# A change to a kernel

A Trainium2 kernel in raw Bass. Each change is traced through the code before it is run; then its result is given, and at the end why.

## The inputs

From the reference program:

~~~python
D_MODEL = 1024
BATCH = 1
SEQ = 512
DEPTH = 2
DEC_BATCH = 8
DEC_SEQ = 8
PAST_LEN = 256
PAGE_SIZE = 128
N_HEADS_A = 8
HEAD_DIM_A = 64
WIDTH_A = N_HEADS_A * HEAD_DIM_A
Q_BLOCK = 128
WIDTH_B = 512
N_BLOCKS_B = 8
BLOCK_B = WIDTH_B // N_BLOCKS_B
CONV_B = 4
LRU_C = 8.0
WIDTH_C = 512
CONV_C = 3
N_BRANCH = 3
FFN_HIDDEN = 2816
RMS_EPS = 1e-6
IN_SIZES = (WIDTH_A, WIDTH_A, WIDTH_A, N_HEADS_A, WIDTH_B, WIDTH_B, WIDTH_C, WIDTH_C, WIDTH_C, N_BRANCH * D_MODEL)
N_IN = 3 * WIDTH_A + N_HEADS_A + 2 * WIDTH_B + 3 * WIDTH_C + N_BRANCH * D_MODEL
N_MIX = WIDTH_A + WIDTH_B + WIDTH_C
kernel_name = 'fox_rglru_shortconv_macaron_step'
~~~

The reference program's inputs, by name, type and shape:

~~~text
x_prompt: float32 [1, 512, 1024]
x_sample: float32 [8, 8, 1024]
cache_k: float32 [20, 2, 128, 8, 64]
cache_v: float32 [20, 2, 128, 8, 64]
cache_logf: float32 [20, 2, 128, 8]
state_lru_h: float32 [8, 2, 512]
state_lru_conv: float32 [8, 2, 3, 512]
state_sc_conv: float32 [8, 2, 2, 512]
page_table: int32 [8, 2]
ffn1_norm: float32 [2, 1024]
ffn1_w_in: float32 [2, 1024, 5632]
ffn1_w_out: float32 [2, 2816, 1024]
mix_norm: float32 [2, 1024]
w_in: float32 [2, 1024, 7176]
b_forget: float32 [2, 8]
q_norm: float32 [2, 64]
k_norm: float32 [2, 64]
lru_conv_w: float32 [2, 4, 512]
lru_conv_b: float32 [2, 512]
lru_wa: float32 [2, 8, 64, 64]
lru_ba: float32 [2, 512]
lru_wx: float32 [2, 8, 64, 64]
lru_bx: float32 [2, 512]
lru_lambda: float32 [2, 512]
sc_conv_w: float32 [2, 3, 512]
w_branch: float32 [2, 1536, 1024]
w_out: float32 [2, 1024, 1024]
ffn2_norm: float32 [2, 1024]
ffn2_w_in: float32 [2, 1024, 5632]
ffn2_w_out: float32 [2, 2816, 1024]
~~~

## The kernel

This version passes the check below. Parts that the changes do not touch are left out, as marked.

~~~python
from contextlib import ExitStack
import concourse.bass as bass
import numpy as np
from concourse import mybir
F32 = mybir.dt.float32
F32R = mybir.dt.float32r
BF16 = mybir.dt.bfloat16
I32 = mybir.dt.int32
ALU = mybir.AluOpType
ACT = mybir.ActivationFunctionType
AX = mybir.AxisListType
P = 128
D = 1024
KD = D // P
DEPTH = 2
SEQ = 512
QB = SEQ // P
SB, ST = 8, 8
NS = SB * ST
N = SEQ + NS
HF = N // 2
H, HD = 8, 64
PAIRS = H // 2
WID = 512
FFN = 2816
EPS = 1e-6
PAGE = 128
NPG = 2
PAST = NPG * PAGE
N_IN = 3 * WID + H + 2 * WID + 3 * WID + 3 * D
COL_Q, COL_K, COL_V, COL_F = 0, WID, 2 * WID, 3 * WID
COL_BX = COL_F + H
COL_BY, COL_SB, COL_SC, COL_SX, COL_G = (COL_BX + WID * n for n in range(1, 6))
CONV_B, CONV_C = 4, 3
HB_, HC_ = CONV_B - 1, CONV_C - 1
STEP_B, STEP_C = HB_ + ST, HC_ + ST
UB, UC = HB_ + SEQ + SB * STEP_B, HC_ + SEQ + SB * STEP_C
XB, XCW = UB - HB_, UC - HC_
SB0, SC0 = HB_ + SEQ, HC_ + SEQ
R_CW, R_CB, R_BA, R_BX, R_LAM, R_SW, R_H0, R_CS, R_SS, NR = 0, 4, 5, 6, 7, 8, 11, 19, 43, 59
O_HP, O_CP, O_SP, O_HS, O_CS, O_SS, NO = 0, 1, 4, 6, 14, 38, 54
C_ID, C_ONE, C_BONE, C_IND, C_MREP, C_REP, C_SEL, C_M12 = 0, 128, 256, 384, 896, 960, 1088, 1104
C_KEEP = 1106
C_MD, C_MS = C_KEEP, C_KEEP + P
NCONST = C_KEEP + 2 * P
NEG = -1e30
F_W = 2 * H
X_LOADS, IN_LOADS = 3, 21
class Stage:
    def __init__(self, plan, steps, units, tiles):
        assert steps == 1 or (units % 2 == 0 and tiles % 4 == 0)
        self.steps, self.units, self.tiles = steps, units, tiles
        self.first_unit, self.first_tile = plan["units"], plan["tiles"]
        plan["units"] += steps * units
        plan["tiles"] += steps * tiles
        self.plan = plan
    def slot(self, k):
        return (self.first_tile + k) % 4
    def turn(self, k, layer, step=0):
        whole = self.plan["layer_tiles"] // 4
        return layer * whole + step * (self.tiles // 4) + (self.plan["before"] + self.first_tile + k) // 4
    def unit(self, k, layer, step=0):
        return layer * self.plan["layer_units"] + step * self.units + self.first_unit + k
    def unit_slot(self, k):
        return (self.first_unit + k) % 2
AHEAD = 3
PRE_TILES = 12
def make_plan():
    plan = {"units": 0, "tiles": 0, "before": PRE_TILES, "layer_tiles": 0, "layer_units": 0}
    s = {}
    def ffn(name):
        s[name + "norm"] = Stage(plan, 1, 0, 1)
        s[name] = []
        for pairs in (4, 4, 3):
            s[name].append((Stage(plan, pairs, 2, 4), Stage(plan, 2, 2, 4), 2 * pairs))
    ffn("ffn1")
    s["mixnorm"] = Stage(plan, 1, 0, 1)
    s["fv"] = Stage(plan, 1, 2, 8)
    s["pair"] = Stage(plan, PAIRS, 4, 24)
    s["state"] = Stage(plan, 1, 0, 1)
    s["merge"] = Stage(plan, 4, 6, 12)
    s["out"] = Stage(plan, 2, 2, 4)
    ffn("ffn2")
    plan["tiles_used"] = plan["tiles"]
    plan["tiles"] += -plan["tiles"] % 4
    plan["layer_tiles"], plan["layer_units"] = plan["tiles"], plan["units"]
    assert plan["units"] % 2 == 0
    return s, plan
def sequences(buf, first, step, at, n):
    return buf[:, first:first + SB * step].rearrange("p (s c) -> p s c", c=step)[:, :, at:at + n]
def one_each(buf, at):
    return buf[:, SB0:SB0 + SB * STEP_B].rearrange("p (s c) -> p s c", c=STEP_B)[:, :, at]
def build(nc, t_in, t_out):
    S, plan = make_plan()
    with ExitStack() as ctx:
        ctx.enter_context(nc.allow_non_contiguous_dma(reason="one value per partition: forget biases"))
        def sem(name):
            return ctx.enter_context(nc.semaphore(name))
        def sb(name, shape, dt=F32, where=ctx):
            return where.enter_context(nc.sbuf_tensor(name, shape, dt))
        ps = [ctx.enter_context(nc.psum_tensor(f"ps{i}", [P, 2, 512], F32)) for i in range(4)]
# ... lines 102 to 104 left out
        wraw = sb("wraw", [P, 2, KD * 256])
        whi = sb("whi", [P, 2, KD * P], F32R)
        wlo = sb("wlo", [P, 2, KD * P], F32R)
# ... lines 108 to 125 left out
        small = sb("small", [P, 64])
        tmp = [sb(f"tmp{i}", [P, UB + 1]) for i in range(7)]
        ident = const[:, C_ID:C_ID + P]
        ones = const[:, C_ONE:C_ONE + P]
        bones = const[:, C_BONE:C_BONE + P]
        with ExitStack() as m:
            ah = sb("ah", [P, 8, N], F32R, m)
            al = sb("al", [P, 8, N], F32R, m)
        with ExitStack() as m:
            xin = sb("xin", [P, 5, D], F32, m)
            rows = sb("rows", [NR, DEPTH, WID], F32, m)
            rowsg = sb("rowsg", [26, DEPTH, P], F32, m)
            cmask = sb("cmask", [P, 2 * P], F32, m)
            spt = [sb(f"spt{i}", [P, DEPTH, 4], F32, m) for i in range(5)]
        with ExitStack() as m:
            yout = sb("yout", [P, 5, D], F32, m)
        with ExitStack() as m:
            o = sb("o", [P, 12, N], F32, m)
            with ExitStack() as m2:
# ... lines 145 to 153 left out
                ck = sb("ck", [96, SEQ], BF16, m2)
                cq = [sb(f"cq{i}", [96, SEQ], BF16, m2) for i in range(2)]
                rhss = sb("rhss", [P, 3 * P], F32, m2)
                lhss = sb("lhss", [P, P], F32, m2)
                qeo = [sb(f"qeo{i}", [P, P], F32, m2) for i in range(2)]
                cs = sb("cs", [P, PAST + ST], F32, m2)
                lfp = sb("lfp", [P, NPG, 2 * NS], F32, m2)
                lf = sb("lf", [F_W, N], F32, m2)
                vp = sb("vp", [P, 5, P], F32, m2)
                vtok = sb("vtok", [P, 5, WID], F32, m2)
                kout = sb("kout", [P, 5, P], F32, m2)
                lfo = sb("lfo", [P, 5, H], F32, m2)
                fcol = sb("fcol", [P, NO], F32, m2)
                fout = sb("fout", [P, 4, NO], F32, m2)
                prow = sb("prow", [P, NR], F32, m2)
            with ExitStack() as m2:
                sb("over_kv", [P, SB * NPG * P + SEQ], F32, m2)
                vhi = sb("vhi", [P, 2, KD * P], F32R, m2)
                vlo = sb("vlo", [P, 2, KD * P], F32R, m2)
            with ExitStack() as m2:
                oh = sb("oh", [P, 12, N], F32R, m2)
                merged = sb("merged", [P, KD, N], F32, m2)
# ... lines 176 to 183 left out
        unit_loaded = [sem(f"unit_loaded{i}") for i in range(2)]
        hi_ready, lo_ready = sem("hi_ready"), sem("lo_ready")
        filled = [sem(f"filled{i}") for i in range(4)]
        freed = [sem(f"freed{i}") for i in range(4)]
        consts_ready = sem("consts_ready")
        pre_done = sem("pre_done")
        sq_ready, sq_added = sem("sq_ready"), sem("sq_added")
        rstd_ready, hh_ready, h_ready = sem("rstd_ready"), sem("hh_ready"), sem("h_ready")
        by_ready, gelu_ready, gate_ready = sem("by_ready"), sem("gelu_ready"), sem("gate_ready")
        silu_ready, a_ready = sem("silu_ready"), sem("a_ready")
        wf_loaded, wf_hi, wf_ready = sem("wf_loaded"), sem("wf_hi"), sem("wf_ready")
        lfp_loaded, lfp_ready = sem("lfp_loaded"), sem("lfp_ready")
        absz_ready, expz_ready, logf_ready = sem("absz_ready"), sem("expz_ready"), sem("logf_ready")
        v_stored, k_stored, lf_stored, f_stored = sem("v_stored"), sem("k_stored"), sem("lf_stored"), sem("f_stored")
        sample_pv, sample_rows = sem("sample_pv"), sem("sample_rows")
        kv_loaded, wab_loaded = sem("kv_loaded"), sem("wab_loaded")
        qk_squared, qk_ready = sem("qk_squared"), sem("qk_ready")
# ... lines 201 to 208 left out
        def wait_apart(eng, what, value):
            if not isinstance(value, int):
                value = eng.snap(value)
                eng.compute_val(value)
            eng.wait_ge(pre_done, 1)
            eng.wait_ge(what, value)
        def cols(k):
            return ps[k][:, :, 0:HF]
        def chunk(buf, at):
            return buf[:, bass.ds(at, 1), :].rearrange("p a n -> p (a n)")
        def norm_gain(L, at):
            return gains[:, bass.ds(L, 1), bass.ds(at, 1)].rearrange("p l n -> p (l n)")
        LOGIT_ORDER = ((0, 2, 3, 1), (1, 0, 2, 3))
        def logits(e, qb):
            pr = S["pair"]
            if qb == 1:
                return ps[pr.slot(10)][:, e, 0:2 * P]
            own = ps[pr.slot((9, 11)[e])]
            return own[:, 1, :] if qb == 3 else own[:, 0, 0:P] if qb == 0 else own[:, 0, P:4 * P]
        def two(ap):
            return ap.rearrange("p (b n) -> p b n", b=2)
        def raw_tile(u, j, rowwise=False):
            if rowwise:
                return wraw[:, u, j * 4 * P:(j + 1) * 4 * P].rearrange("p (k c) -> p k c", c=P)
            return wraw[:, u, :].rearrange("p (k c) -> p k c", c=256)[:, :, j * P:(j + 1) * P]
        def split_tile(buf, j, rowwise=False):
            n = 4 if rowwise else KD
            return buf[:, j, 0:n * P].rearrange("p (k c) -> p k c", c=P)
        def ahead(st, k):
            k2 = k + 2
            rowwise = st is S["pair"] and k2 in (6, 7)
            return k2 // 2, k2 % 2, rowwise
        block = ctx.enter_context(nc.Block())
        @block.sync
        def _(sp):
            sp.dma_start(const[:, :], t_in["const_table"][:, 0:C_KEEP]).then_inc(x_loaded, 16)
            sp.dma_start(xin[:, 0:4, :], t_in["x_prompt"].rearrange("a (b p) d -> p (a b) d", p=P)).then_inc(x_loaded, 16)
            sp.dma_start(xin[0:NS, 4, :], t_in["x_sample"].rearrange("s t d -> (s t) d")).then_inc(x_loaded, 16)
            for n, name in enumerate(("ffn1_norm", "mix_norm", "ffn2_norm")):
                sp.dma_start(rowsg[8 * n:8 * n + 8, :, :], t_in[name].rearrange("l (k p) -> k l p", p=P)).then_inc(in_loaded, 16)
# ... lines 249 to 274 left out
            def ffn(name, L):
                w1, w2 = name + "_w_in", name + "_w_out"
                done = 0
                for st_in, st_out, kc in S[name]:
                    with sp.Fori(0, st_in.steps) as i:
                        load(st_in, 0, L, i, (w1, 0, KD, i * 256 + done * P, 256))
                        load(st_in, 1, L, i, (w1, 0, KD, i * 256 + (done * P + FFN), 256))
                    with sp.Fori(0, 2) as i:
                        for k in range(2):
                            load(st_out, k, L, i, (w2, done, kc, i * 512 + 256 * k, 256))
                    if name == "ffn1" and done == 0:
                        past_forgets(L)
                    done += kc
# ... lines 288 to 307 left out
                    def pages_of(name):
                        for s in range(SB):
                            for g in range(NPG):
                                page = sp.value_load(pages[0:1, s * NPG + g:s * NPG + g + 1], min_val=0, max_val=t_in["cache_k"].shape[0] - 1)
                                src = t_in[name].rearrange("a l t h d -> a l t (h d)")[bass.ds(page, 1), bass.ds(L, 1), :, bass.ds(p * P, P)]
                                sp.dma_start(kv[:, s * NPG + g, :], src.rearrange("a b t n -> (a b t) n")).then_inc(kv_loaded, 16)
# ... lines 314 to 350 left out
        def _(pe):
            def wait_psum(st, k, L, i=0):
                pe.wait_ge(freed[st.slot(k)], st.turn(k, L, i))
            def wait_weights(st, w, L, i=0):
                pe.wait_ge(lo_ready, st.unit(0, L, i) * 2 + (w + 1 + AHEAD))
            def project(slot, w, chunks, rhs_hi, rhs_lo, start=True, stop=True, before=None):
                for c, k in enumerate(chunks):
                    if before is not None:
# ... lines 359 to 365 left out
            def plain(st, k, w, chunks, rhs_hi, rhs_lo, L, i=0, before=None):
                wait_weights(st, w, L, i)
                wait_psum(st, k, L, i)
                project(st.slot(k), w, chunks, rhs_hi, rhs_lo, before=before).then_inc(filled[st.slot(k)], 1)
            def norm(st, n, L):
                pe.wait_ge(sq_added, L * 24 + 8 * (n + 1))
                wait_psum(st, 0, L)
                for half in range(2):
                    last = pe.matmul(ps[st.slot(0)][:, half, 0:HF], ones, tmp[6][:, half * HF:half * HF + HF],
                                     start=True, stop=True)
                last.then_inc(filled[st.slot(0)], 1)
            def ffn(name, n, L):
                def chunk_ready(c):
                    pe.wait_ge(h_ready, L * 24 + (8 * n + c + 1))
                done = 0
                for st_in, st_out, kc in S[name]:
                    if done == 0:
                        plain(st_in, 0, 0, range(KD), hh, hl, L, 0, before=chunk_ready)
                        norm(S[name + "norm"], n, L)
                        for k in range(1, 4):
                            plain(st_in, k, k, range(KD), hh, hl, L, 0)
                    with pe.Fori(1 if done == 0 else 0, st_in.steps) as i:
                        for k in range(4):
                            plain(st_in, k, k, range(KD), hh, hl, L, i)
                    first = done
                    done += kc
                    def hidden_ready(c):
                        if c == 0:
                            pe.wait_ge(a_ready, L * 44 + (22 * (n // 2) + done - 2))
                        elif c >= kc - 2:
                            pe.wait_ge(a_ready, L * 44 + (22 * (n // 2) + first + c + 1))
                    with pe.Fori(0, 2) as i:
                        for k in range(4):
                            plain(st_out, k, k, range(kc), ah, al, L, i, before=hidden_ready if k == 0 else None)
            pe.wait_ge(x_loaded, X_LOADS * 16)
            for c in range(KD):
                if c >= 4:
# ... lines 403 to 631 left out
        def _(act):
            def wait_tile(st, k, L, i=0):
                act.wait_ge(filled[st.slot(k)], st.turn(k, L, i) + 1)
            def split_ahead(st, w, k, L, i=0, into=whi):
                if k is not None:
                    wait_tile(st, k, L, i)
                u, j, rowwise = ahead(st, w)
                base = st.first_unit + u
                slot = base % 2
                act.wait_ge(unit_loaded[slot], L * (plan["layer_units"] // 2 * 32) + i * (st.units // 2 * 32) + (base // 2 + 1) * 32)
                act.activation(split_tile(into, j, rowwise), raw_tile(slot, j, rowwise), ACT.Copy).then_inc(hi_ready, 1)
            def root(st, L):
                wait_tile(st, 0, L)
                act.activation(two(tmp[6][:, 0:N]), cols(st.slot(0)), ACT.Sqrt, bias=eps[:, 0:1]).then_inc(freed[st.slot(0)], 1)
            def update(st, q0, L, gain_row=None, gain_at=0):
                with act.Fori(0, 2) as i:
                    for k in range(4):
                        split_ahead(st, k, k, L, i)
                        if q0 is None:
                            continue
                        wait_apart(act, freed[st.slot(k)], st.turn(k, L, i) + 1)
                        if gain_row is not None:
                            act.activation(chunk(hh, i * 4 + k), chunk(x, i * 4 + k), ACT.Copy,
                                           scale=norm_gain(gain_row, i * 4 + (gain_at + k))).then_inc(hh_ready, 1)
                        wait_apart(act, sq_added, L * 24 + i * 4 + (q0 + k - 1))
                        act.activation(tmp[2 + k % 2][:, 0:N], chunk(x, i * 4 + k), ACT.Square).then_inc(sq_ready, 1)
            def ffn(name, n, L):
                root(S[name + "norm"], L)
                done = 0
                for part, (st_in, st_out, kc) in enumerate(S[name]):
                    with act.Fori(0, st_in.steps) as i:
                        for k in range(4):
                            split_ahead(st_in, k, k, L, i)
                            if k < 2:
                                act.wait_ge(freed[st_in.slot(k)], st_in.turn(k, L, i) + 1)
                                act.activation(tmp[k][:, 0:N], tmp[k][:, 0:N], ACT.Silu).then_inc(silu_ready, 1)
                    if part < 2:
                        update(st_out, None, L)
                    elif n == 0:
                        update(st_out, 8, L, L, 8)
                    else:
                        update(st_out, 24, L, L + 1)
                    done += kc
            act.wait_ge(pre_done, 1)
            for c in range(KD):
                act.wait_ge(filled[c % 4], c // 4 + 1)
                act.activation(x[:, c, 0:SEQ], ps[c % 4][:, 0, :], ACT.Copy)
                act.activation(x[:, c, SEQ:N], ps[c % 4][:, 1, 0:NS], ACT.Copy).then_inc(freed[c % 4], 1)
                act.drain()
                if c >= 2:
                    act.wait_ge(sq_added, c - 1)
                act.activation(tmp[2 + c % 2][:, 0:N], x[:, c, :], ACT.Square).then_inc(sq_ready, 1)
            act.wait_ge(filled[0], 3)
            act.activation(par_all[:, :, :], ps[0][:, :, 0:4 * NR], ACT.Copy).then_inc(freed[0], 1)
            act.wait_ge(filled[1], 3)
            act.activation(gains[:, 0:DEPTH, :].rearrange("p l n -> p (l n)"), ps[1][:, 0, 0:52], ACT.Copy).then_inc(freed[1], 1)
            for g in (10, 11):
                act.wait_ge(filled[g % 4], g // 4 + 1)
                act.activation(small[:, 60:61], ps[g % 4][:, 0, 0:1], ACT.Copy).then_inc(freed[g % 4], 1)
                act.drain()
            act.drain()
            def first_weights(j):
                act.wait_ge(unit_loaded[0], 32)
                act.activation(split_tile(whi, j), raw_tile(0, j), ACT.Copy).then_inc(hi_ready, 1)
            first_weights(0)
            for c in range(KD):
                act.activation(hh[:, c, :], x[:, c, :], ACT.Copy, scale=gains[:, 0, c:c + 1]).then_inc(hh_ready, 1)
            first_weights(1)
            act.wait_ge(pre_done, 2)
# ... lines 701 to 735 left out
                    def free(k):
                        return freed[pr.slot(k)]
# ... lines 738 to 849 left out
        def _(dve):
            def wait_tile(st, k, L, i=0):
                dve.wait_ge(filled[st.slot(k)], st.turn(k, L, i) + 1)
            def split_ahead(st, w, L, i=0, hi=whi, lo=wlo):
                u, j, rowwise = ahead(st, w)
                slot = (st.first_unit + u) % 2
                dve.wait_ge(hi_ready, st.unit(0, L, i) * 2 + (w + 3))
                dve.tensor_tensor(split_tile(lo, j, rowwise), raw_tile(slot, j, rowwise), split_tile(hi, j, rowwise).bitcast(F32),
                                  ALU.subtract).then_inc(lo_ready, 1)
            def rstd(st, L):
                dve.wait_ge(freed[st.slot(0)], st.turn(0, L) + 1)
                dve.reciprocal(tmp[6][:, 0:N], tmp[6][:, 0:N])
                return dve.drain()
            def update(st, L, half, h0=None, gain_row=None, gain_at=0):
                with dve.Fori(0, 2) as i:
                    for k in range(4):
                        wait_tile(st, k, L, i)
                        xm = chunk(x, i * 4 + k)
                        dve.scalar_tensor_tensor(out=two(xm), in0=cols(st.slot(k)), scalar=half, in1=two(xm), op0=ALU.mult, op1=ALU.add)\
                            .then_inc(freed[st.slot(k)], 1)
                        split_ahead(st, k, L, i)
                        if gain_row is not None:
                            dve.wait_ge(hh_ready, L * 24 + i * 4 + (h0 + k + 1))
                            dve.scalar_tensor_tensor(out=chunk(hl, i * 4 + k), in0=xm, scalar=norm_gain(gain_row, i * 4 + (gain_at + k)),
                                                     in1=chunk(hh, i * 4 + k).bitcast(F32), op0=ALU.mult, op1=ALU.subtract)\
                                .then_inc(h_ready, 1)
            def ffn(name, n, L):
                rstd(S[name + "norm"], L)
                done = 0
                for part, (st_in, st_out, kc) in enumerate(S[name]):
                    with dve.Fori(0, st_in.steps) as i:
                        for k in range(4):
                            wait_tile(st_in, k, L, i)
                            pf = tmp[k if k < 2 else 2 + k]
                            dve.tensor_tensor(two(pf[:, 0:N]), two(tmp[6][:, 0:N]), cols(st_in.slot(k)), ALU.mult)\
                                .then_inc(freed[st_in.slot(k)], 1)
                            if k < 2:
                                split_ahead(st_in, k, L, i)
                                continue
                            j = i * 2 + (k - 2)
                            dve.drain()
                            dve.wait_ge(silu_ready, L * 44 + i * 2 + (22 * (n // 2) + done + k - 1))
                            dve.tensor_tensor(pf[:, 0:N], pf[:, 0:N], tmp[k - 2][:, 0:N], ALU.mult)
                            dve.drain()
                            dve.tensor_copy(chunk(ah, j), pf[:, 0:N])
                            dve.drain()
                            dve.tensor_tensor(chunk(al, j), pf[:, 0:N], chunk(ah, j).bitcast(F32), ALU.subtract).then_inc(a_ready, 1)
                            split_ahead(st_in, k, L, i)
                    if part == 2:
                        update(st_out, L, 0.5, *((8, L, 8) if n == 0 else (24, L + 1)))
                    else:
                        update(st_out, L, 0.5)
                    done += kc
            def log1p(t, r, s, s2, acc, between=None):
                dve.tensor_scalar(r, t, 2.0, None, ALU.add)
                dve.drain()
                dve.reciprocal(r, r)
                dve.drain()
                dve.tensor_tensor(s, t, r, ALU.mult)
                dve.drain()
                dve.tensor_tensor(s2, s, s, ALU.mult)
                dve.drain()
                dve.tensor_scalar(acc, s2, 1.0 / 17, None, ALU.mult)
                for k in range(15, 1, -2):
                    if k == 7 and between:
                        between()
                    dve.drain()
                    dve.scalar_tensor_tensor(out=acc, in0=acc, scalar=1.0 / k, in1=s2, op0=ALU.add, op1=ALU.mult)
                dve.drain()
                dve.scalar_tensor_tensor(out=acc, in0=acc, scalar=1.0, in1=s, op0=ALU.add, op1=ALU.mult)
                dve.drain()
                dve.tensor_scalar(acc, acc, 2.0, None, ALU.mult)
                dve.drain()
# ... lines 923 to 936 left out
            def first_weights(j):
                dve.wait_ge(hi_ready, j + 1)
                dve.tensor_tensor(split_tile(wlo, j), raw_tile(0, j), split_tile(whi, j).bitcast(F32), ALU.subtract).then_inc(lo_ready, 1)
# ... lines 940 to 957 left out
            with dve.Fori(0, DEPTH) as L:
# ... lines 959 to 988 left out
                def splits():
                    split_ahead(fv, 2, L)
                    split_ahead(fv, 3, L)
# ... lines 992 to 1024 left out
                with dve.Fori(0, PAIRS) as p:
                    it = L * PAIRS + p
                    def free(k):
                        return freed[pr.slot(k)]
# ... lines 1029 to 1085 left out
                    def maximum(e, qb):
                        return dve.tensor_reduce(small[:, 32 + 4 * e + qb:33 + 4 * e + qb], logits(e, qb)[:, 0:(qb + 1) * P], AX.X, ALU.max)
                    def negated(e):
                        dve.drain()
                        dve.tensor_scalar(small[:, 4 * e:4 * e + 4], small[:, 32 + 4 * e:36 + 4 * e], -1.0, None, ALU.mult).then_inc(max_ready, 1)
# ... lines 1091 to 1138 left out
                    A, I_, R_, T_, XC_ = tmp[0], tmp[1], tmp[4], tmp[5], tmp[3]
# ... lines 1140 to 1182 left out
                with dve.Fori(0, mg.steps) as i:
                    for b in range(3):
                        for j in range(4):
# ... lines 1186 to 1194 left out
                            if b == 0:
                                dve.tensor_tensor(mt, two(tmp[j - 2][:, 0:N]), cols(mg.slot(k)), ALU.mult).then_inc(freed[mg.slot(k)], 1)
                                dve.drain()
                            else:
                                t = two(tmp[2 + j][:, 0:N])
                                dve.tensor_tensor(t, two(tmp[j - 2][:, 0:N]), cols(mg.slot(k)), ALU.mult).then_inc(freed[mg.slot(k)], 1)
                                dve.drain()
                                dve.tensor_tensor(mt, mt, t, ALU.add)
                            if b == 2:
# ... lines 1204 to 1206 left out
                                dve.drain()
                                dve.tensor_tensor(chunk(ml, c), chunk(merged, c), chunk(mh, c).bitcast(F32), ALU.subtract).then_inc(m_ready, 1)
                update(S["out"], L, 1.0, 16, L, 16)
                ffn("ffn2", 2, L)
                dve.wait_ge(f_stored, L * 96 + 96)
        @block.gpsimd
        def _(pool):
            def add_squares(base):
                for m in range(KD):
                    if m == 0:
                        wait_apart(pool, sq_ready, base + (m + 1))
                        pool.tensor_copy(tmp[6][:, 0:N], tmp[2][:, 0:N]).then_inc(sq_added, 1)
                    else:
                        pool.drain()
                        pool.wait_ge(sq_ready, base + (m + 1))
                        pool.tensor_tensor(tmp[6][:, 0:N], tmp[6][:, 0:N], tmp[2 + m % 2][:, 0:N], ALU.add).then_inc(sq_added, 1)
            add_squares(0)
            with pool.Fori(0, DEPTH) as L:
                add_squares(L * 24 + 8)
                fv, pr, st = S["fv"], S["pair"], S["state"]
                for k in (1, 2, 4, 5):
                    wait_apart(pool, freed[fv.slot(k)], fv.turn(k, L) + 1)
                dst = t_out["prompt_v"].rearrange("a l (b p) h d -> l p (a b) (h d)", p=P)[bass.ds(L, 1)]
                pool.dma_start(dst.rearrange("l p b n -> p (l b) n"), vtok[:, 0:4, :]).then_inc(v_stored, 16)
                dst = t_out["sample_v"].rearrange("s l t h d -> l s t (h d)")[bass.ds(L, 1)].rearrange("l s t n -> (l s) t n")
                pool.dma_start(dst, vtok[NS:P, 4, :]).then_inc(v_stored, 16)
                wait_apart(pool, freed[fv.slot(7)], fv.turn(7, L) + 1)
                dst = t_out["prompt_logf"].rearrange("a l (b p) h -> l p (a b) h", p=P)[bass.ds(L, 1)]
                pool.dma_start(dst.rearrange("l p b n -> p (l b) n"), lfo[:, 0:4, :]).then_inc(lf_stored, 16)
                dst = t_out["sample_logf"].rearrange("s l t h -> l s t h")[bass.ds(L, 1)].rearrange("l s t n -> (l s) t n")
                pool.dma_start(dst, lfo[NS:P, 4, :]).then_inc(lf_stored, 16)
                with pool.Fori(0, PAIRS) as p:
                    wait_apart(pool, filled[pr.slot(15)], pr.turn(15, L, p) + 1)
                    pool.tensor_copy(vp[:], vtok[:, :, bass.ds(p * P, P)]).then_inc(vp_ready, 1)
                    wait_apart(pool, freed[pr.slot(16)], pr.turn(16, L, p) + 1)
                    dst = t_out["prompt_k"].rearrange("a l (b p) h d -> l p (a b) (h d)", p=P)[bass.ds(L, 1), :, :, bass.ds(p * P, P)]
                    pool.dma_start(dst.rearrange("l p b n -> p (l b) n"), kout[:, 0:4, :]).then_inc(k_stored, 16)
                    dst = t_out["sample_k"].rearrange("s l t h d -> l s t (h d)")[bass.ds(L, 1), :, :, bass.ds(p * P, P)]
                    pool.dma_start(dst.rearrange("l s t n -> (l s) t n"), kout[NS:P, 4, :])\
                        .then_inc(k_stored, 16)
                wait_apart(pool, freed[st.slot(0)], st.turn(0, L) + 1)
                for name, r, n in (("prompt_lru_h", O_HP, 1), ("prompt_lru_conv", O_CP, HB_), ("prompt_sc_conv", O_SP, HC_),
                                   ("sample_lru_h", O_HS, SB), ("sample_lru_conv", O_CS, HB_), ("sample_sc_conv", O_SS, HC_)):
                    out = t_out[name]
                    if len(out.shape) == 3:
                        dst = out[:, bass.ds(L, 1), :].rearrange("s l n -> (s l) n")
                        pool.dma_start(dst, frow[r:r + n, :]).then_inc(f_stored, 16)
                    elif name.startswith("prompt"):
                        dst = out[:, bass.ds(L, 1), :, :].rearrange("s l r n -> (s l r) n")
                        pool.dma_start(dst, frow[r:r + n, :]).then_inc(f_stored, 16)
                    else:
                        dst = out[:, bass.ds(L, 1), :, :].rearrange("s l r n -> (s l) r n")
                        pool.dma_start(dst, frow[r:r + n * SB, :]).then_inc(f_stored, 16)
                add_squares(L * 24 + 16)
                add_squares(L * 24 + 24)
def constants():
    c = np.zeros((P, NCONST), np.float32)
    r = np.arange(P)
    c[:, C_ID:C_ID + P] = np.eye(P)
    c[:, C_ONE:C_ONE + P] = 1.0 / D
    c[:, C_BONE:C_BONE + P] = (r[:, None] // HD == r[None] // HD) / HD
    row_s, row_h = r % NS // H, r % H
    col_s, col_h, col_q = r // 16, r // ST % 2, r % ST
    for p in range(PAIRS):
        c[:, C_IND + p * P:C_IND + (p + 1) * P] = (row_s[:, None] == col_s) & (row_h[:, None] == 2 * p + col_h)
    n = np.arange(NS)
    c[:, C_MREP:C_MREP + NS] = row_s[:, None] == n // ST
    c[:H, C_REP:C_REP + P] = np.arange(H)[:, None] == r % H
    part = r % 32
    for h in range(H):
        c[:96, C_SEL + 2 * h] = (part == H + h)[:96]
        c[:96, C_SEL + 2 * h + 1] = (part == h)[:96]
    c[:96, C_M12] = -(part < H)[:96].astype(np.float32)
    c[:96, C_M12 + 1] = ((part >= H) & (part < 2 * H))[:96]
    c[:, C_MD:C_MD + P] = np.where(r[None] <= r[:, None], 0.0, NEG)
    key_s, key_t = (r - NS) // ST, (r - NS) % ST
    seen = (r[None] >= NS) & (key_s[None] == col_s[:, None]) & (key_t[None] <= col_q[:, None])
    c[:, C_MS:C_MS + P] = np.where(seen, 0.0, NEG)
    return c
_OUTS = [
# ... lines 1287 to 1292 left out
def kernel(**inputs):
# ... lines 1294 to 1300 left out
    t_in = {name[3:]: nc.dram_tensor(name, a.shape, _mybir.dt.from_np(a.dtype), kind="ExternalInput").ap()
            for name, a in arrays.items()}
    t_out = {name: nc.dram_tensor(f"out_{name}", shape, _mybir.dt.float32, kind="ExternalOutput").ap()
# ... lines 1304 to 1308 left out
~~~

## The check

Each version is built for the chip and then run in the instruction-level simulator with its race detector on. The run must end, and the outputs must be finite and agree with the reference within bounds. A version can fail by a data race, a semaphore race, a deadlock, NaN or inf, wrong values, a read of memory that it has not written, or a refusal by the build. The simulator fills memory that was never written with NaN and refuses most reads of bytes that still belong to an earlier tile.

## Change 1, to the kernel above

~~~diff
--- before.py
+++ after.py
@@ -63,6 +63,10 @@
         return layer * self.plan["layer_units"] + step * self.units + self.first_unit + k
     def unit_slot(self, k):
         return (self.first_unit + k) % 2
+M_B11, M_T1, M_T2, M_T3, M_B21, M_B22, M_T4 = range(7)
+MOVING = (M_B11, M_T1, M_T2, M_B22, M_T3, M_B21, M_T4)
+DONE_NO = {0: 1, 1: 2, 2: 3, 4: 4, 5: 5}
+COPY_NO = {2: 1, 3: 2, 4: 3, 6: 4}
 AHEAD = 3
 PRE_TILES = 12
 def make_plan():
@@ -129,8 +133,13 @@
         ones = const[:, C_ONE:C_ONE + P]
         bones = const[:, C_BONE:C_BONE + P]
         with ExitStack() as m:
-            ah = sb("ah", [P, 8, N], F32R, m)
-            al = sb("al", [P, 8, N], F32R, m)
+            ah = sb("ah", [P, 6, N], F32R, m)
+            al = sb("al", [P, 6, N], F32R, m)
+        with ExitStack() as m:
+            bh = sb("bh", [P, 7, 4, HF], F32R, m)
+            bl = sb("bl", [P, 7, 4, HF], F32R, m)
+            kept = sb("kept", [P, 4, 3, HF], F32, m)
+            wsum = sb("wsum", [P, 4, 4 * P], F32, m)
         with ExitStack() as m:
             xin = sb("xin", [P, 5, D], F32, m)
             rows = sb("rows", [NR, DEPTH, WID], F32, m)
@@ -191,6 +200,9 @@
         rstd_ready, hh_ready, h_ready = sem("rstd_ready"), sem("hh_ready"), sem("h_ready")
         by_ready, gelu_ready, gate_ready = sem("by_ready"), sem("gelu_ready"), sem("gate_ready")
         silu_ready, a_ready = sem("silu_ready"), sem("a_ready")
+        mov_raw, mov_hi, mov_ready = sem("mov_raw"), sem("mov_hi"), sem("mov_ready")
+        wsum_ready, comb_hi, comb_lo = sem("wsum_ready"), sem("comb_hi"), sem("comb_lo")
+        product_done, part_copied = sem("product_done"), sem("part_copied")
         wf_loaded, wf_hi, wf_ready = sem("wf_loaded"), sem("wf_hi"), sem("wf_ready")
         lfp_loaded, lfp_ready = sem("lfp_loaded"), sem("lfp_ready")
         absz_ready, expz_ready, logf_ready = sem("absz_ready"), sem("expz_ready"), sem("logf_ready")
@@ -234,6 +246,26 @@
         def split_tile(buf, j, rowwise=False):
             n = 4 if rowwise else KD
             return buf[:, j, 0:n * P].rearrange("p (k c) -> p k c", c=P)
+        def ring(buf, q):
+            r = q % 4
+            return buf[:, r // 2, r % 2 * 4 * P:(r % 2 + 1) * 4 * P].rearrange("p (k c) -> p k c", c=P)
+        def block_of(u, kh, mh_):
+            return wraw[:, u, :].rearrange("p (k c) -> p k c", c=256)[:, 4 * kh:4 * kh + 4, mh_ * P:mh_ * P + P]
+        def summed(j):
+            return wsum[:, j, :].rearrange("p (k c) -> p k c", c=P)
+        def weights_of(st, u, m):
+            slot = (st.first_unit + u) % 2
+            if m == 0:
+                return block_of(slot, 0, 0)
+            if m == 5:
+                return block_of(slot, 1, 0)
+            if m == 6:
+                return block_of(slot, 1, 1)
+            return summed(m - 1)
+        def scratch(u):
+            return tmp[(0, 4)[u % 2]], tmp[(1, 5)[u % 2]]
+        def part_no(n, part):
+            return 2 * (n // 2) + part
         def ahead(st, k):
             k2 = k + 2
             rowwise = st is S["pair"] and k2 in (6, 7)
@@ -374,6 +406,37 @@
                     last = pe.matmul(ps[st.slot(0)][:, half, 0:HF], ones, tmp[6][:, half * HF:half * HF + HF],
                                      start=True, stop=True)
                 last.then_inc(filled[st.slot(0)], 1)
+            def seven(st, g, L):
+                for u in range(4):
+                    i, k0 = u // 2, 2 * (u % 2)
+                    first, second = ps[st.slot(k0)], ps[st.slot(k0 + 1)]
+                    a, b, c = first[:, 0, 0:HF], first[:, 1, 0:HF], second[:, 0, 0:HF]
+                    for m, bank in enumerate((a, c, a, c, a, b, a)):
+                        q = 7 * u + m
+                        if m < 6:
+                            pe.wait_ge(comb_lo, L * 96 + (24 * g + 6 * u + m + 1))
+                        else:
+                            pe.wait_ge(lo_ready, st.unit(0, L) * 2 + (2 * u + 2 + AHEAD))
+                        if m < 2:
+                            wait_psum(st, k0 + m, L, i)
+                        if m in COPY_NO:
+                            pe.wait_ge(part_copied, L * 64 + (16 * g + 4 * u + COPY_NO[m]))
+                        if q == 0:
+                            pe.wait_ge(mov_ready, L * 64 + (16 * g + 4))
+                        wh, wl = ring(whi, q), ring(wlo, q)
+                        x_ = MOVING[m]
+                        for kk in range(4):
+                            if u == 0 and m >= 2:
+                                pe.wait_ge(mov_ready, L * 64 + (16 * g + 4 + 3 * kk + (1 if x_ in (M_T2, M_T3) else 3 if x_ == M_T4 else 2)))
+                            for t, (weights, moving) in enumerate(((wh, bh), (wh, bl), (wl, bh))):
+                                last = pe.matmul(bank, weights[:, kk, :], moving[:, x_, kk, :], start=(m in (0, 1, 5) and kk == 0 and t == 0),
+                                                 stop=(m in (3, 5, 6) and kk == 3 and t == 2), skip_group_check=True)
+                        if m == 3:
+                            last.then_inc(filled[st.slot(k0 + 1)], 1)
+                        elif m == 6:
+                            last.then_inc(filled[st.slot(k0)], 1)
+                        else:
+                            last.then_inc(product_done, 1)
             def ffn(name, n, L):
                 def chunk_ready(c):
                     pe.wait_ge(h_ready, L * 24 + (8 * n + c + 1))
@@ -387,13 +450,16 @@
                     with pe.Fori(1 if done == 0 else 0, st_in.steps) as i:
                         for k in range(4):
                             plain(st_in, k, k, range(KD), hh, hl, L, i)
-                    first = done
+                    part = done // 8
                     done += kc
+                    if part < 2:
+                        seven(st_out, part_no(n, part), L)
+                        continue
                     def hidden_ready(c):
                         if c == 0:
-                            pe.wait_ge(a_ready, L * 44 + (22 * (n // 2) + done - 2))
+                            pe.wait_ge(a_ready, L * 12 + (6 * (n // 2) + kc - 2))
                         elif c >= kc - 2:
-                            pe.wait_ge(a_ready, L * 44 + (22 * (n // 2) + first + c + 1))
+                            pe.wait_ge(a_ready, L * 12 + (6 * (n // 2) + c + 1))
                     with pe.Fori(0, 2) as i:
                         for k in range(4):
                             plain(st_out, k, k, range(kc), ah, al, L, i, before=hidden_ready if k == 0 else None)
@@ -655,19 +721,95 @@
                                            scale=norm_gain(gain_row, i * 4 + (gain_at + k))).then_inc(hh_ready, 1)
                         wait_apart(act, sq_added, L * 24 + i * 4 + (q0 + k - 1))
                         act.activation(tmp[2 + k % 2][:, 0:N], chunk(x, i * 4 + k), ACT.Square).then_inc(sq_ready, 1)
+            def raw_loaded(st, u, L):
+                base = st.first_unit + u
+                act.wait_ge(unit_loaded[base % 2], L * (plan["layer_units"] // 2 * 32) + (base // 2 + 1) * 32)
+            def comb_split(st, g, q, L):
+                u, m = divmod(q, 7)
+                if m in (0, 5, 6):
+                    raw_loaded(st, u, L)
+                else:
+                    act.wait_ge(wsum_ready, L * 64 + (16 * g + 4 * u + m))
+                ins = act.activation(ring(whi, q), weights_of(st, u, m), ACT.Copy)
+                if m < 6:
+                    ins.then_inc(comb_hi, 1)
+                else:
+                    ins.then_inc(hi_ready, 2)
+            def moving_early(g, c, L):
+                act.wait_ge(mov_raw, L * 48 + (12 * g + c + 1))
+                act.activation(bh[:, M_B11:M_T1 + 1, c, :], kept[:, c, 0:3:2, :], ACT.Copy).then_inc(mov_hi, 1)
+            def moving_sums(g, kk, L):
+                act.wait_ge(mov_raw, L * 48 + (12 * g + 4 + 2 * kk + 1))
+                act.activation(bh[:, M_T2:M_T3 + 1, kk, :], two(tmp[2][:, 0:N]), ACT.Copy).then_inc(mov_hi, 1)
+            def moving_late(g, kk, L):
+                act.activation(bh[:, M_B21:M_B22 + 1, kk, :], two(tmp[4 + kk % 2][:, 0:N]), ACT.Copy).then_inc(mov_hi, 1)
+                act.wait_ge(mov_raw, L * 48 + (12 * g + 4 + 2 * kk + 2))
+                act.activation(bh[:, M_T4, kk, :], tmp[3][:, 0:HF], ACT.Copy).then_inc(mov_hi, 1)
+            def gates_seven(st, st_out, g, L):
+                for i in range(4):
+                    for k in range(4):
+                        if i == 3 and k >= 2:
+                            wait_tile(st, k, L, i)
+                            comb_split(st_out, g, 2 * k - 4, L)
+                            comb_split(st_out, g, 2 * k - 3, L)
+                        else:
+                            split_ahead(st, k, k, L, i)
+                        c = 2 * i + k - 2
+                        if k < 2:
+                            act.wait_ge(freed[st.slot(k)], st.turn(k, L, i) + 1)
+                            act.activation(tmp[k][:, 0:N], tmp[k][:, 0:N], ACT.Silu).then_inc(silu_ready, 1)
+                        elif c < 4:
+                            moving_early(g, c, L)
+                        elif c < 7:
+                            moving_sums(g, c - 4, L)
+                            moving_late(g, c - 4, L)
+            def out_seven(st, g, L):
+                for u in range(4):
+                    i, k0 = u // 2, 2 * (u % 2)
+                    first, second = ps[st.slot(k0)], ps[st.slot(k0 + 1)]
+                    one, other = scratch(u)
+                    for m in range(7):
+                        q = 7 * u + m
+                        if m == 3:
+                            wait_tile(st, k0 + 1, L, i)
+                        elif m == 6:
+                            wait_tile(st, k0, L, i)
+                        else:
+                            act.wait_ge(product_done, L * 80 + (20 * g + 5 * u + DONE_NO[m]))
+                        if m == 0:
+                            act.activation(one[:, 0:HF], first[:, 0, 0:HF], ACT.Copy, scale=0.5).then_inc(part_copied, 1)
+                        elif m == 1:
+                            act.activation(other[:, HF:N], second[:, 0, 0:HF], ACT.Copy, scale=0.5).then_inc(part_copied, 1)
+                        elif m == 2:
+                            act.activation(one[:, HF:N], first[:, 0, 0:HF], ACT.Copy, scale=0.5).then_inc(part_copied, 1)
+                        elif m == 4:
+                            act.activation(other[:, 0:HF], first[:, 0, 0:HF], ACT.Copy, scale=0.5).then_inc(part_copied, 1)
+                        if q == 1:
+                            moving_late(g, 3, L)
+                        if q + 4 < 28:
+                            comb_split(st, g, q + 4, L)
+                        elif q == 25:
+                            split_ahead(st, 2, None, L, 1)
+                        elif q == 27:
+                            split_ahead(st, 3, None, L, 1)
+                        if q == 0:
+                            moving_sums(g, 3, L)
             def ffn(name, n, L):
                 root(S[name + "norm"], L)
                 done = 0
                 for part, (st_in, st_out, kc) in enumerate(S[name]):
+                    if part < 2:
+                        gates_seven(st_in, st_out, part_no(n, part), L)
+                        out_seven(st_out, part_no(n, part), L)
+                        done += kc
+                        continue
                     with act.Fori(0, st_in.steps) as i:
                         for k in range(4):
                             split_ahead(st_in, k, k, L, i)
                             if k < 2:
                                 act.wait_ge(freed[st_in.slot(k)], st_in.turn(k, L, i) + 1)
                                 act.activation(tmp[k][:, 0:N], tmp[k][:, 0:N], ACT.Silu).then_inc(silu_ready, 1)
-                    if part < 2:
-                        update(st_out, None, L)
-                    elif n == 0:
+                    if n == 0:
                         update(st_out, 8, L, L, 8)
                     else:
                         update(st_out, 24, L, L + 1)
@@ -873,10 +1015,95 @@
                             dve.scalar_tensor_tensor(out=chunk(hl, i * 4 + k), in0=xm, scalar=norm_gain(gain_row, i * 4 + (gain_at + k)),
                                                      in1=chunk(hh, i * 4 + k).bitcast(F32), op0=ALU.mult, op1=ALU.subtract)\
                                 .then_inc(h_ready, 1)
+            def comb_split(st, g, q, L):
+                u, m = divmod(q, 7)
+                if m < 6:
+                    dve.wait_ge(comb_hi, L * 96 + (24 * g + 6 * u + m + 1))
+                else:
+                    dve.wait_ge(hi_ready, st.unit(0, L) * 2 + (2 * u + 2))
+                ins = dve.tensor_tensor(ring(wlo, q), weights_of(st, u, m), ring(whi, q).bitcast(F32), ALU.subtract)
+                if m < 6:
+                    ins.then_inc(comb_lo, 1)
+                else:
+                    ins.then_inc(lo_ready, 2)
+            def moving_lo(g, at, a, b, c, raw, L):
+                dve.wait_ge(mov_hi, L * 64 + (16 * g + at + 1))
+                dve.tensor_tensor(bl[:, a:b, c, :], raw, bh[:, a:b, c, :].bitcast(F32), ALU.subtract).then_inc(mov_ready, 1)
+            def gates_seven(st, st_out, g, s0, L):
+                for i in range(4):
+                    for k in range(4):
+                        wait_tile(st, k, L, i)
+                        pf = tmp[k if k < 2 else 2 + k]
+                        dve.tensor_tensor(two(pf[:, 0:N]), two(tmp[6][:, 0:N]), cols(st.slot(k)), ALU.mult).then_inc(freed[st.slot(k)], 1)
+                        if k < 2:
+                            split_ahead(st, k, L, i)
+                            continue
+                        c = 2 * i + k - 2
+                        dve.drain()
+                        dve.wait_ge(silu_ready, L * 44 + (s0 + i * 2 + k - 1))
+                        if c < 4:
+                            dve.tensor_tensor(kept[:, c, 0:2, :], two(pf[:, 0:N]), two(tmp[k - 2][:, 0:N]), ALU.mult)
+                            dve.drain()
+                            dve.tensor_tensor(kept[:, c, 2, :], kept[:, c, 1, :], kept[:, c, 0, :], ALU.subtract).then_inc(mov_raw, 1)
+                            split_ahead(st, k, L, i)
+                            moving_lo(g, c, M_B11, M_T1 + 1, c, kept[:, c, 0:3:2, :], L)
+                            continue
+                        kk = c - 4
+                        dve.tensor_tensor(pf[:, 0:N], pf[:, 0:N], tmp[k - 2][:, 0:N], ALU.mult)
+                        dve.drain()
+                        dve.tensor_tensor(tmp[2][:, 0:HF], pf[:, HF:N], kept[:, kk, 2, :], ALU.subtract)
+                        dve.tensor_tensor(tmp[2][:, HF:N], pf[:, HF:N], kept[:, kk, 1, :], ALU.subtract).then_inc(mov_raw, 1)
+                        dve.drain()
+                        dve.tensor_tensor(tmp[3][:, 0:HF], pf[:, 0:HF], tmp[2][:, 0:HF], ALU.subtract).then_inc(mov_raw, 1)
+                        if i < 3:
+                            split_ahead(st, k, L, i)
+                        else:
+                            comb_split(st_out, g, 2 * k - 4, L)
+                        moving_lo(g, 4 + 3 * kk, M_T2, M_T3 + 1, kk, two(tmp[2][:, 0:N]), L)
+                        if i == 3:
+                            comb_split(st_out, g, 2 * k - 3, L)
+                        moving_lo(g, 5 + 3 * kk, M_B21, M_B22 + 1, kk, two(pf[:, 0:N]), L)
+                        moving_lo(g, 6 + 3 * kk, M_T4, M_T4 + 1, kk, tmp[3][:, 0:HF].rearrange("p (a n) -> p a n", a=1), L)
+            def out_seven(st, g, L):
+                for u in range(4):
+                    i, k0 = u // 2, 2 * (u % 2)
+                    first, second = ps[st.slot(k0)], ps[st.slot(k0 + 1)]
+                    one, other = scratch(u)
+                    up, down = x[:, 2 * u, :], x[:, 2 * u + 1, :]
+                    for m in range(7):
+                        q = 7 * u + m
+                        if m == 3:
+                            wait_tile(st, k0 + 1, L, i)
+                            dve.scalar_tensor_tensor(out=up[:, HF:N], in0=second[:, 0, 0:HF], scalar=0.5, in1=up[:, HF:N], op0=ALU.mult, op1=ALU.add)\
+                                .then_inc(freed[st.slot(k0 + 1)], 1)
+                        elif m == 5:
+                            dve.wait_ge(product_done, L * 80 + (20 * g + 5 * u + 5))
+                            dve.scalar_tensor_tensor(out=up[:, 0:HF], in0=first[:, 1, 0:HF], scalar=0.5, in1=up[:, 0:HF], op0=ALU.mult, op1=ALU.add)
+                            dve.wait_ge(part_copied, L * 64 + (16 * g + 4 * u + 4))
+                            dve.tensor_tensor(down[:, HF:N], down[:, HF:N], other[:, 0:HF], ALU.add)
+                            dve.drain()
+                            dve.tensor_tensor(up, up, one[:, 0:N], ALU.add)
+                            dve.tensor_tensor(down[:, HF:N], down[:, HF:N], other[:, HF:N], ALU.add)
+                        elif m == 6:
+                            dve.drain()
+                            wait_tile(st, k0, L, i)
+                            dve.scalar_tensor_tensor(out=down[:, 0:HF], in0=first[:, 0, 0:HF], scalar=0.5, in1=down[:, 0:HF], op0=ALU.mult, op1=ALU.add)\
+                                .then_inc(freed[st.slot(k0)], 1)
+                        if q + 4 < 28:
+                            comb_split(st, g, q + 4, L)
+                        elif q == 25:
+                            split_ahead(st, 2, L, 1)
+                        elif q == 27:
+                            split_ahead(st, 3, L, 1)
             def ffn(name, n, L):
                 rstd(S[name + "norm"], L)
                 done = 0
                 for part, (st_in, st_out, kc) in enumerate(S[name]):
+                    if part < 2:
+                        gates_seven(st_in, st_out, part_no(n, part), 22 * (n // 2) + done, L)
+                        out_seven(st_out, part_no(n, part), L)
+                        done += kc
+                        continue
                     with dve.Fori(0, st_in.steps) as i:
                         for k in range(4):
                             wait_tile(st_in, k, L, i)
@@ -895,10 +1122,7 @@
                             dve.drain()
                             dve.tensor_tensor(chunk(al, j), pf[:, 0:N], chunk(ah, j).bitcast(F32), ALU.subtract).then_inc(a_ready, 1)
                             split_ahead(st_in, k, L, i)
-                    if part == 2:
-                        update(st_out, L, 0.5, *((8, L, 8) if n == 0 else (24, L + 1)))
-                    else:
-                        update(st_out, L, 0.5)
+                    update(st_out, L, 0.5, *((8, L, 8) if n == 0 else (24, L + 1)))
                     done += kc
             def log1p(t, r, s, s2, acc, between=None):
                 dve.tensor_scalar(r, t, 2.0, None, ALU.add)
@@ -1220,8 +1444,22 @@
                         pool.drain()
                         pool.wait_ge(sq_ready, base + (m + 1))
                         pool.tensor_tensor(tmp[6][:, 0:N], tmp[6][:, 0:N], tmp[2 + m % 2][:, 0:N], ALU.add).then_inc(sq_added, 1)
+            def weight_sums(st, g, L):
+                for u in range(4):
+                    base = st.first_unit + u
+                    slot = base % 2
+                    a11, a12, a21, a22 = (block_of(slot, kh, mh_) for mh_ in range(2) for kh in range(2))
+                    wait_apart(pool, unit_loaded[slot], L * (plan["layer_units"] // 2 * 32) + (base // 2 + 1) * 32)
+                    for j, (x0, x1, op) in enumerate(((a21, a22, ALU.add), (summed(0), a11, ALU.subtract), (a12, summed(1), ALU.subtract),
+                                                      (a11, a21, ALU.subtract))):
+                        if u:
+                            wait_apart(pool, comb_lo, L * 96 + (24 * g + 6 * u - 4 + j))
+                        pool.tensor_tensor(summed(j), x0, x1, op).then_inc(wsum_ready, 1)
+                        pool.drain()
             add_squares(0)
             with pool.Fori(0, DEPTH) as L:
+                for part in range(2):
+                    weight_sums(S["ffn1"][part][1], part_no(0, part), L)
                 add_squares(L * 24 + 8)
                 fv, pr, st = S["fv"], S["pair"], S["state"]
                 for k in (1, 2, 4, 5):
@@ -1258,6 +1496,8 @@
                         dst = out[:, bass.ds(L, 1), :, :].rearrange("s l r n -> (s l) r n")
                         pool.dma_start(dst, frow[r:r + n * SB, :]).then_inc(f_stored, 16)
                 add_squares(L * 24 + 16)
+                for part in range(2):
+                    weight_sums(S["ffn2"][part][1], part_no(2, part), L)
                 add_squares(L * 24 + 24)
 def constants():
     c = np.zeros((P, NCONST), np.float32)
~~~

### Trace

1. Hunks in order.
- `M_*`, `MOVING`, `DONE_NO`, `COPY_NO`: orders of seven products.
- `ah`/`al` shrink from 8 to 6 chunks. A new overlay scope adds `bh`, `bl`, `kept`, `wsum`.
- Semaphores `mov_*`, `wsum_ready`, `comb_*`, `product_done`, `part_copied`.
- Helpers `ring`, `block_of`, `summed`, `weights_of`, `scratch`, `part_no`.
- PE: `seven` replaces `plain` for the out stages of parts 0 and 1; the `a_ready` counts change.
- ACT: `gates_seven`, `out_seven` replace `update(st_out, None, L)`.
- DVE: the same pair, and x is accumulated from PSUM and from tmp scratch.
- Pool: `weight_sums` before `add_squares(L*24+8)` and before `add_squares(L*24+24)`.
- The sync engine is untouched.

2. Algebra. `block_of(slot, kh, mh_)` yields a11=(0,0), a12=(kh1,mh0), a21=(kh0,mh1), a22. The sums are S1=a21+a22, S2=S1-a11, S4=a12-S2, S3=a11-a21. Moving operands: `kept[..2]`=b12-b11, T2=b22-T1, T3=b22-b12, and `tmp[3]`=b21-T2, the negated T4. Bank a gathers P1, +P6, +P7, -P4; bank c gathers P5, +P3; bank b holds P2. Then `up` gets P1+P2 and U2+P5+P3, and `down` gets U3-P4 and U3+P5. This is the Winograd form, with 0.5 on every term.

3. Weight counts. Entering `seven`, the combs of q=0..3 go into quarters 0..3 after `wait_tile(st, k)` for k=2 and 3, so halves 0 and 1 are free. Trip q writes comb q+4 after product q. The last trips: q=25 frees quarters 0 and 1 (q=24, 25), q=27 frees 2 and 3, where `split_ahead(st, 2, ...)` and `(st, 3, ...)` write. DVE waits `hi_ready` at (first+2)*2+5 = 2*first+9, which is four units of 2 plus 1. PE for m=6 waits 2u+2+AHEAD, consistent with `plain`.

4. Other counts per part: `comb_lo` 24 (96 per layer), `wsum_ready` 16, `mov_raw` 4+8=12, `mov_hi` and `mov_ready` 4+12=16, `product_done` 20, `part_copied` 16. All match their multipliers 96, 64, 48, 64, 80, 64. `a_ready` now counts only part 2: 6 per FFN, 12 per layer. These agree.

5. Deadlock at the seam? DVE at i=3, k=3 waits for `mov_hi` 13+1, produced by ACT's `moving_sums(g, 3, L)` after product 0. PE's q=0 needs comb 0 and `mov_ready` 4; q=1 needs comb 1. Both were issued at k=2. `moving_late(3)` follows product 1. PE's q=2 needs comb 2, which DVE issues before that wait. No cycle. Pool at unit u waits 6u-4+j; unit u-1 with m=j+1 gives 6(u-1)+j+2, the same number.

6. PSUM. PE m=2 rewrites bank a only after copy 1; m=3 rewrites c after copy 2; m=4 and m=6 wait for copies 3 and 4. DVE reads b, another bank, while PE adds m=6 into a. `start` falls on m=0, 1, 5 only, each on its own bank, so no clear hits an open group. The PSUM page of the Trainium skill allows a synchronised read in the middle of a group.

7. Scratch. Is `tmp[1]` overwritten by ACT at q=1 while DVE still reads the silu at i=3, k=3? ACT ran `moving_sums(3)` at the end of q=0, and its `mov_raw` wait follows that read on DVE. `tmp[4]`/`tmp[5]` at u=1 follow PE's wait for all 16 `mov_ready`. Reuse at u=2 follows `freed` from u=0. DVE's read-after-write pairs in x have `dve.drain()` between them.

8. Does `wsum` get overwritten at u=0, where `if u:` skips the wait? The load into that raw slot should follow later splits on DVE, but `load` is left out; this order appears likely and is not settled by print.

9. Overlay extents. `bh` is 7*4*288*4 = 32256 bytes per partition, `bl` the same, `kept` 13824, `wsum` 8192: the scope covers 0..86528. Formerly the FFN scope was `ah`+`al` = 2*8*576*4 = 36864. So FFN writes now reach 49664 bytes further into space shared with the mixer scope. Every buffer formerly above 36864 needs a new ordering check, and no wait on the sync engine was added.

10. Which such buffers are touched during an FFN? The sync engine runs `if name == "ffn1" and done == 0: past_forgets(L)`, after part 0's weight loads, so forget pages are fetched while the FFN runs. By its name and `lfp_loaded` the target is `lfp`; the body is left out. `lfp` is in `m2`, after `o` (27648), after the left-out lines 145 to 153 (call them X bytes), after `ck` 1024, `cq` 2048, `rhss` 1536, `lhss` 512, `qeo` 1024, `cs` 1056: offset 34848+X. It lies above `wsum` only if X is at least 51680.

11. How large can X be? After `lfp` begins, `m2` holds about 20 KiB (`lfp` 1024, `lf` 2304, `vp` 2560, `vtok` 10240, `kout` 2560 and small ones), so `m2` ends near 55012+X. Persistent space: `wraw` 16384, `whi`+`wlo` 16384, seven `tmp` 16912, const 4424, and x, hh, hl at 18432 each: about 109400, plus left-out tables. The SBUF page of the Trainium skill gives about 208 KiB usable, leaving less than about 103 KB for overlays and X below about 48 KB. On that budget `lfp` starts below 86528 and lies under `bl`, `kept` or `wsum`. X itself cannot be read, so this is strong inference, not proof.

12. What follows if it overlaps? At L=0 the DMA writes `lfp` while PE reads `bl` for the later products, and DVE writes `bl` or `kept` again (or Pool writes `wsum`) for part 1. No printed wait of ACT, DVE, PE or Pool in the new functions names `lfp_loaded`, and the fetch waits for nothing in part 1. Two accesses to the same bytes are then unordered, unless the left-out lines order them. Before the change, `lfp` at 34848+X needed only X of about 2 KB to clear 36864.

13. A second exposure: Pool's stores from `vtok`, `kout` and `lfo` are DMAs that read space at 40736+X and up. `ffn2` now writes `wsum` there. No new wait on `v_stored`, `k_stored` or `lf_stored` is printed; `dve.wait_ge(f_stored, L * 96 + 96)` comes only after `ffn2`. Left-out waits in the mixer may cover some of these.

14. Weighing. Algebra, counters, PSUM order and scratch hold. The weak place is the grown overlay: a forget-page DMA placed inside `ffn1` meets a scope that now reaches 86528 bytes. The expected first failure is a data race between that DMA and the new FFN buffers in the first layer. A pass remains possible if the left-out lines place `lfp` above the new extent.

Verdict before the run: it fails with a data race (chance of passing: 36 in 100).

### Result

The version read memory that it had not written, or went out of bounds.

~~~text
RuntimeError: Attempt to read data for sbuf tensor lfp (id: 73) accessed memory that's potentially conflicting with
  - kept (line 104, 
~~~

## Trying a fix

Step 12 found this overlap: `past_forgets` fills `lfp` during `ffn1` part 0, then part 1 rewrites `kept` on the same bytes. The message reports the later read of `lfp` (id 73) against `kept`; its list is cut after "line 104,". The load must follow part 1.

~~~diff
--- before.py
+++ after.py
@@ -315,5 +315,5 @@
                         for k in range(2):
                             load(st_out, k, L, i, (w2, done, kc, i * 512 + 256 * k, 256))
-                    if name == "ffn1" and done == 0:
+                    if name == "ffn1" and done == 16:
                         past_forgets(L)
                     done += kc
@@ -1496,4 +1496,6 @@
                         dst = out[:, bass.ds(L, 1), :, :].rearrange("s l r n -> (s l) r n")
                         pool.dma_start(dst, frow[r:r + n * SB, :]).then_inc(f_stored, 16)
+                for what, n in ((v_stored, 32), (lf_stored, 32), (k_stored, PAIRS * 32), (f_stored, 96)):
+                    wait_apart(pool, what, L * n + n)
                 add_squares(L * 24 + 16)
                 for part in range(2):
~~~

The forget load now follows part 2's last weight load, which likely waits for splits made after part 1, so `kept` is dead; part 2 writes only 27648 bytes. Pool's waits, 32, 32, 128 and 96 per layer, put `ffn2` behind the stores of step 13. No printed FFN line consumes `lfp`, so no cycle appears. A left-out early load or a buffer initialised once could still clash with the larger scope. Chance of passing: 72 in 100.

The patched version passed the check.

The pass confirms that the load, issued after part 2's weights, keeps `lfp` intact until it is read; the patched version was not run on a chip. This cures the fault, though the order rests on waits inside the left-out `load`. A sync wait on `a_ready` for `L * 12 + 6` would make it explicit. The load's overlap with part 1 is given up. Pool's four waits, never run alone, are unproven and may over-order.

## Why change 1 failed

The deciding rule is in the check's description: most reads of bytes that belong to another tile are refused. Before the change the FFN scope ended at 36864. The message sets `lfp` against `kept`, which by step 9's sizes spans 64512 to 78336, so `lfp` lay beyond that old end and an early load was safe.

A chip would be harmed too (not run): the addresses are the same. FFN values replace the past forgets.

The trace in hindsight. Steps 9 to 12 reached the right buffer and the right overlap. Step 12's "Two accesses to the same bytes are then unordered" is refuted by the run: both had executed before the refused read, and the race detector reported nothing. Step 14 went wrong by making a data race the forecast. It did not ask what happens when the load lands in time: its data, still to be read, is then overwritten. That is loss of a live tile, the refused-read case in the check's description.

Step 14 also left a pass open against step 11's own sum: about 212,800 - 109400 - 55012 gives X of at most about 48,400, so `lfp` ends by about 84,300, under 86528 for every such X. Some shapes in that sum are inferred from use.

Step 13's exposure was not tested by the failing run, whose message is about `lfp`. The patched version puts Pool's waits there, and its pass does not show whether they were needed.

To carry over. When a change enlarges one of several scopes that share SBUF by turns, list each tensor of the other scopes that is filled early or read late, and check that its bytes lie outside the enlarged scope, or that the enlarged scope uses none of those bytes from the start of the fill to the end of the last read. Ask first whether live data is overwritten, and only then whether the writes race.
